# Sub-layer normalisation of the differential attention: order of the Scalar and Vector engine work around the head loop

A Trainium2 kernel in raw Bass, reviewed for correctness before it was run.

## The reference

~~~python
import jax, jax.numpy as jnp
from jax import lax
import numpy as np
import math
D_MODEL = 1024
BATCH = 1
SEQ = 256
DEPTH = 2
N_META = 16
HEAD_DIM = 64
A_Q_HEADS = D_MODEL // HEAD_DIM
A_KV_HEADS = A_Q_HEADS // 4
IDX_HEADS = 8
IDX_DIM = 64
B_HEADS = D_MODEL // HEAD_DIM
D_FF = 4 * D_MODEL
BLOCK = 128
TOPK_MAX = 256
ROPE_THETA = 10000.0
EPS = 1e-6
N_A = DEPTH // 2
N_B = DEPTH - N_A
A_Q_W = A_Q_HEADS * HEAD_DIM
A_KV_W = A_KV_HEADS * HEAD_DIM
IDX_Q_W = IDX_HEADS * IDX_DIM
A_SPLITS = (A_Q_W, A_Q_W + A_KV_W, A_Q_W + 2 * A_KV_W,
            A_Q_W + 2 * A_KV_W + IDX_Q_W, A_Q_W + 2 * A_KV_W + IDX_Q_W + IDX_DIM)
A_IN_W = A_SPLITS[-1] + IDX_HEADS
B_W = B_HEADS * HEAD_DIM
KV_IN_W = 2 * B_W + B_HEADS
def rms_norm(x, g):
    xf = x.astype(jnp.float32)
    y = xf * lax.rsqrt(jnp.mean(xf * xf, axis=-1, keepdims=True) + EPS)
    return (y * g.astype(jnp.float32)).astype(x.dtype)
def rope_tables(T, dim):
    inv = 1.0 / (ROPE_THETA ** (jnp.arange(0, dim, 2, dtype=jnp.float32) / dim))
    ang = jnp.arange(T, dtype=jnp.float32)[:, None] * inv[None, :]
    return jnp.cos(ang), jnp.sin(ang)
def rope(x, cos, sin):
    x1, x2 = jnp.split(x, 2, axis=-1)
    c = cos[None, :, None, :]
    s = sin[None, :, None, :]
    return jnp.concatenate([x1 * c - x2 * s, x1 * s + x2 * c], axis=-1).astype(x.dtype)
def sq_relu_mlp(x, w1, w2):
    h = jax.nn.relu(x @ w1)
    return (h * h) @ w2
def dsa_attention(h, w_in, q_gain, k_gain, w_out, cos, sin, topk):
    B, T, _ = h.shape
    R = A_Q_HEADS // A_KV_HEADS
    nblk = T // BLOCK
    q, k, v, qi, ki, wi = jnp.split(h @ w_in, list(A_SPLITS), axis=-1)
    q = rope(rms_norm(q.reshape(B, T, A_Q_HEADS, HEAD_DIM), q_gain), cos, sin)
    k = rope(rms_norm(k.reshape(B, T, A_KV_HEADS, HEAD_DIM), k_gain), cos, sin)
    v = v.reshape(B, T, A_KV_HEADS, HEAD_DIM)
    qi = rope(qi.reshape(B, T, IDX_HEADS, IDX_DIM), cos, sin)
    ki = rope(ki[:, :, None, :], cos, sin)[:, :, 0, :]
    wi = wi.astype(jnp.float32) * (IDX_HEADS ** -0.5 * IDX_DIM ** -0.5)
    qb = q.reshape(B, nblk, BLOCK, A_KV_HEADS, R, HEAD_DIM)
    qib = qi.reshape(B, nblk, BLOCK, IDX_HEADS, IDX_DIM)
    wib = wi.reshape(B, nblk, BLOCK, IDX_HEADS)
    key_pos = jnp.arange(T)
    scale = HEAD_DIM ** -0.5
    def per_seq(args):
        qb_s, qib_s, wib_s, k_s, v_s, ki_s = args
        def per_block(bargs):
            blk, q_blk, qi_blk, w_blk = bargs
            qpos = blk * BLOCK + jnp.arange(BLOCK)
            causal = key_pos[None, :] <= qpos[:, None]
            logits = jnp.einsum('qhd,sd->qhs', qi_blk, ki_s,
                                preferred_element_type=jnp.float32)
            score = jnp.einsum('qh,qhs->qs', w_blk, jax.nn.relu(logits))
            score = jnp.where(causal, score, -jnp.inf)
            _, idx = lax.top_k(score, topk)
            valid = idx <= qpos[:, None]
            k_sel = k_s[idx]
            v_sel = v_s[idx]
            s = jnp.einsum('qgrd,qkgd->qgrk', q_blk, k_sel,
                           preferred_element_type=jnp.float32) * scale
            s = jnp.where(valid[:, None, None, :], s, -jnp.inf)
            p = jax.nn.softmax(s, axis=-1).astype(v_s.dtype)
            return jnp.einsum('qgrk,qkgd->qgrd', p, v_sel)
        return lax.map(per_block, (jnp.arange(nblk), qb_s, qib_s, wib_s))
    o = lax.map(per_seq, (qb, qib, wib, k, v, ki))
    return o.reshape(B, T, A_Q_W) @ w_out
def shared_kv(h, w_kv, f_bias, k_gain):
    B, T, _ = h.shape
    k, v, fl = jnp.split(h @ w_kv, [B_W, 2 * B_W], axis=-1)
    k = rms_norm(k.reshape(B, T, B_HEADS, HEAD_DIM), k_gain)
    v = v.reshape(B, T, B_HEADS, HEAD_DIM)
    log_f = jax.nn.log_sigmoid(fl.astype(jnp.float32) + f_bias.astype(jnp.float32))
    c = jnp.cumsum(log_f, axis=1).transpose(0, 2, 1)
    return k, v, c
def fox_attention(h, w_q, q_gain, w_out, k, v, c):
    B, T, _ = h.shape
    q = rms_norm((h @ w_q).reshape(B, T, B_HEADS, HEAD_DIM), q_gain)
    scale = HEAD_DIM ** -0.5
    outs = []
    for blk in range(T // BLOCK):
        q0, q1 = blk * BLOCK, (blk + 1) * BLOCK
        s = jnp.einsum('bqhd,bshd->bhqs', q[:, q0:q1], k[:, :q1],
                       preferred_element_type=jnp.float32) * scale
        decay = c[:, :, q0:q1, None] - c[:, :, None, :q1]
        causal = jnp.arange(q0, q1)[:, None] >= jnp.arange(q1)[None, :]
        s = jnp.where(causal, s + decay, -jnp.inf)
        p = jax.nn.softmax(s, axis=-1).astype(v.dtype)
        outs.append(jnp.einsum('bhqs,bshd->bqhd', p, v[:, :q1]))
    o = jnp.concatenate(outs, axis=1)
    return o.reshape(B, T, B_W) @ w_out
def first_inputs(seed: int = 0) -> dict:
    key = jax.random.key(seed)
    ks = jax.random.split(key, 18)
    def dense(k, shape, fan_in, scale=1.0):
        return jax.random.normal(k, shape, jnp.float32) * (scale * fan_in ** -0.5)
    def gain(k, shape):
        return 1.0 + 0.02 * jax.random.normal(k, shape, jnp.float32)
    kv_kv = dense(ks[11], (D_MODEL, 2 * B_W), D_MODEL)
    kv_f = dense(ks[17], (D_MODEL, B_HEADS), D_MODEL, 0.25)
    return {
        "x": jax.random.normal(ks[0], (BATCH, SEQ, D_MODEL), jnp.float32),
        "meta_tokens": jax.random.normal(ks[1], (N_META, D_MODEL), jnp.float32),
        "attn_norm": gain(ks[2], (DEPTH, D_MODEL)),
        "mlp_norm": gain(ks[3], (DEPTH, D_MODEL)),
        "mlp_w1": dense(ks[4], (DEPTH, D_MODEL, D_FF), D_MODEL),
        "mlp_w2": dense(ks[5], (DEPTH, D_FF, D_MODEL), D_FF),
        "a_w_in": dense(ks[6], (N_A, D_MODEL, A_IN_W), D_MODEL),
        "a_q_gain": gain(ks[7], (N_A, HEAD_DIM)),
        "a_k_gain": gain(ks[8], (N_A, HEAD_DIM)),
        "a_w_out": dense(ks[9], (N_A, A_Q_W, D_MODEL), A_Q_W),
        "kv_norm": gain(ks[10], (D_MODEL,)),
        "kv_w": jnp.concatenate([kv_kv, kv_f], axis=1),
        "kv_f_bias": jax.random.uniform(ks[12], (B_HEADS,), jnp.float32, 1.0, 4.0),
        "kv_k_gain": gain(ks[13], (HEAD_DIM,)),
        "b_w_q": dense(ks[14], (N_B, D_MODEL, B_W), D_MODEL),
        "b_q_gain": gain(ks[15], (N_B, HEAD_DIM)),
        "b_w_out": dense(ks[16], (N_B, B_W, D_MODEL), B_W),
    }
def first_block(x, meta_tokens, attn_norm, mlp_norm, mlp_w1, mlp_w2,
              a_w_in, a_q_gain, a_k_gain, a_w_out,
              kv_norm, kv_w, kv_f_bias, kv_k_gain,
              b_w_q, b_q_gain, b_w_out):
    B, S, D = x.shape
    T = S + N_META
    Tp = -(-T // BLOCK) * BLOCK
    meta = jnp.broadcast_to(meta_tokens.astype(x.dtype)[None], (B, N_META, D))
    h = jnp.concatenate([meta, x], axis=1)
    h = jnp.pad(h, ((0, 0), (0, Tp - T), (0, 0)))
    cos, sin = rope_tables(Tp, HEAD_DIM)
    topk = min(TOPK_MAX, S // 4)
    shared = None
    for i in range(DEPTH):
        hn = rms_norm(h, attn_norm[i])
        if i < N_A:
            h = h + dsa_attention(hn, a_w_in[i], a_q_gain[i], a_k_gain[i], a_w_out[i],
                                  cos, sin, topk)
        else:
            if i == N_A:
                shared = shared_kv(rms_norm(h, kv_norm), kv_w, kv_f_bias, kv_k_gain)
            j = i - N_A
            h = h + fox_attention(hn, b_w_q[j], b_q_gain[j], b_w_out[j],
                                  shared[0], shared[1], shared[2])
        h = h + sq_relu_mlp(rms_norm(h, mlp_norm[i]), mlp_w1[i], mlp_w2[i])
    return h[:, N_META:N_META + S]
N_MIXERS = 2
N_CONV_LAYERS = (DEPTH + N_MIXERS - 1) // N_MIXERS
N_ATTN_LAYERS = DEPTH // N_MIXERS
CONV_WIDTH = 3
ATT_HEADS = 8
ATT_HEAD_DIM = D_MODEL // (2 * ATT_HEADS)
Q_BLOCK = 128
PEER_HEADS = 8
PEER_KEYS = 128
PEER_N_EXPERTS = PEER_KEYS * PEER_KEYS
PEER_TOPK = 16
PEER_QK_DIM = 256
PEER_HALF = PEER_QK_DIM // 2
PEER_CHUNK = 128
DEEPNORM_ALPHA = (2.0 * DEPTH) ** 0.25
DEEPNORM_BETA = (8.0 * DEPTH) ** -0.25
LN_EPS = 1e-5
def layer_norm(x, g, b):
    xf = x.astype(jnp.float32)
    mu = jnp.mean(xf, axis=-1, keepdims=True)
    var = jnp.mean(jnp.square(xf - mu), axis=-1, keepdims=True)
    return ((xf - mu) * lax.rsqrt(var + LN_EPS)).astype(x.dtype) * g + b
def rms_norm_2(x, g):
    xf = x.astype(jnp.float32)
    return (xf * lax.rsqrt(jnp.mean(xf * xf, axis=-1, keepdims=True) + LN_EPS)).astype(x.dtype) * g
def ada_mod(c, w, b):
    m = jax.nn.silu(c) @ w + b
    shift, scale, gate = jnp.split(m, 3, axis=-1)
    return shift[:, None, :], 1.0 + scale[:, None, :], 1.0 + gate[:, None, :]
def lambda_init_fn(layer_idx):
    return 0.8 - 0.6 * math.exp(-0.3 * layer_idx)
def short_conv_mixer(h, w_in, conv_w, w_out):
    S = h.shape[1]
    gb, gc, xv = jnp.split(h @ w_in, 3, axis=-1)
    z = gc * xv
    zp = jnp.pad(z, ((0, 0), (CONV_WIDTH - 1, 0), (0, 0)))
    zc = conv_w[0] * zp[:, 0:S] + conv_w[1] * zp[:, 1:S + 1] + conv_w[2] * zp[:, 2:S + 2]
    return (gb * zc) @ w_out
def diff_attention(h, w_qkv, lam, subln_g, w_o, lambda_init):
    B, S, _ = h.shape
    H, dh = ATT_HEADS, ATT_HEAD_DIM
    q, k, v = jnp.split(h @ w_qkv, 3, axis=-1)
    q = q.reshape(B, S, H, 2, dh) * (dh ** -0.5)
    k = k.reshape(B, S, H, 2, dh)
    v = v.reshape(B, S, H, 2 * dh)
    lam_f = lam.astype(jnp.float32)
    lam_full = (jnp.exp(jnp.sum(lam_f[0] * lam_f[1])) - jnp.exp(jnp.sum(lam_f[2] * lam_f[3]))
                + lambda_init)
    slopes = 2.0 ** (-(8.0 / H) * jnp.arange(1, H + 1, dtype=jnp.float32))
    kpos = jnp.arange(S)
    nb = S // Q_BLOCK
    qb = q.reshape(B, nb, Q_BLOCK, H, 2, dh).transpose(1, 0, 2, 3, 4, 5)
    def block(args):
        qblk, bi = args
        qpos = bi * Q_BLOCK + jnp.arange(Q_BLOCK)
        s = jnp.einsum('bqhpd,bkhpd->bhpqk', qblk, k).astype(jnp.float32)
        dist = (qpos[:, None] - kpos[None, :]).astype(jnp.float32)
        s = s - slopes[None, :, None, None, None] * dist
        s = jnp.where(dist >= 0, s, -jnp.inf)
        p = jax.nn.softmax(s, axis=-1)
        a = p[:, :, 0] - lam_full * p[:, :, 1]
        return jnp.einsum('bhqk,bkhe->bqhe', a.astype(v.dtype), v)
    o = lax.map(block, (qb, jnp.arange(nb)))
    o = o.transpose(1, 0, 2, 3, 4).reshape(B, S, H, 2 * dh)
    o = rms_norm_2(o, subln_g) * (1.0 - lambda_init)
    return o.reshape(B, S, H * 2 * dh) @ w_o
def peer_ffn(h, w_q, sub_keys, u, v):
    B, S, D = h.shape
    T = B * S
    hc = h.reshape(T // PEER_CHUNK, PEER_CHUNK, D)
    def chunk(xc):
        q = (xc @ w_q).reshape(PEER_CHUNK, PEER_HEADS, 2, PEER_HALF)
        s = jnp.einsum('thpd,pnd->thpn', q, sub_keys).astype(jnp.float32)
        sv, si = lax.top_k(s, PEER_TOPK)
        cand_s = (sv[:, :, 0, :, None] + sv[:, :, 1, None, :]).reshape(
            PEER_CHUNK, PEER_HEADS, PEER_TOPK * PEER_TOPK)
        cand_i = (si[:, :, 0, :, None] * PEER_KEYS + si[:, :, 1, None, :]).reshape(
            PEER_CHUNK, PEER_HEADS, PEER_TOPK * PEER_TOPK)
        top_s, pos = lax.top_k(cand_s, PEER_TOPK)
        idx = jnp.take_along_axis(cand_i, pos, axis=-1)
        g = jax.nn.softmax(top_s, axis=-1).astype(xc.dtype)
        act = jax.nn.gelu(jnp.einsum('td,thkd->thk', xc, u[idx]), approximate=False)
        return jnp.einsum('thk,thkd->td', g * act, v[idx])
    return lax.map(chunk, hc).reshape(B, S, D)
def second_inputs(seed: int = 0) -> dict:
    key = jax.random.key(seed)
    ks = jax.random.split(key, 20)
    D = D_MODEL
    nrm = jax.random.normal
    f32 = jnp.float32
    x = nrm(ks[0], (BATCH, SEQ, D), f32)
    c = nrm(ks[1], (BATCH, D), f32)
    ada_w = nrm(ks[2], (DEPTH, 2, D, 3 * D), f32) * (0.1 * D ** -0.5)
    ada_b = nrm(ks[3], (DEPTH, 2, 3 * D), f32) * 0.02
    ln_g = 1.0 + 0.02 * nrm(ks[4], (DEPTH, 2, D), f32)
    ln_b = 0.02 * nrm(ks[5], (DEPTH, 2, D), f32)
    val_scale = jnp.concatenate([jnp.ones((2 * D,), f32), jnp.full((D,), DEEPNORM_BETA, f32)])
    conv_w_in = nrm(ks[6], (N_CONV_LAYERS, D, 3 * D), f32) * (D ** -0.5) * val_scale
    conv_w = nrm(ks[7], (N_CONV_LAYERS, CONV_WIDTH, D), f32) * (CONV_WIDTH ** -0.5)
    conv_w_out = nrm(ks[8], (N_CONV_LAYERS, D, D), f32) * (D ** -0.5) * DEEPNORM_BETA
    attn_w_qkv = nrm(ks[9], (N_ATTN_LAYERS, D, 3 * D), f32) * (D ** -0.5) * val_scale
    attn_lambda = 0.1 * nrm(ks[10], (N_ATTN_LAYERS, 4, ATT_HEAD_DIM), f32)
    attn_subln_g = 1.0 + 0.02 * nrm(ks[11], (N_ATTN_LAYERS, 2 * ATT_HEAD_DIM), f32)
    attn_w_o = nrm(ks[12], (N_ATTN_LAYERS, D, D), f32) * (D ** -0.5) * DEEPNORM_BETA
    peer_w_q = nrm(ks[13], (DEPTH, D, PEER_HEADS * PEER_QK_DIM), f32) * (D ** -0.5)
    peer_sub_keys = nrm(ks[14], (DEPTH, 2, PEER_KEYS, PEER_HALF), f32) * (PEER_HALF ** -0.5)
    peer_u = nrm(ks[15], (DEPTH, PEER_N_EXPERTS, D), f32) * (D ** -0.5) * DEEPNORM_BETA
    peer_v = nrm(ks[16], (DEPTH, PEER_N_EXPERTS, D), f32) * (PEER_HEADS ** -0.5) * DEEPNORM_BETA
    return {"x": x, "c": c, "ada_w": ada_w, "ada_b": ada_b, "ln_g": ln_g, "ln_b": ln_b,
            "conv_w_in": conv_w_in, "conv_w": conv_w, "conv_w_out": conv_w_out,
            "attn_w_qkv": attn_w_qkv, "attn_lambda": attn_lambda,
            "attn_subln_g": attn_subln_g, "attn_w_o": attn_w_o,
            "peer_w_q": peer_w_q, "peer_sub_keys": peer_sub_keys,
            "peer_u": peer_u, "peer_v": peer_v}
def second_block(x, c, ada_w, ada_b, ln_g, ln_b, conv_w_in, conv_w, conv_w_out,
              attn_w_qkv, attn_lambda, attn_subln_g, attn_w_o,
              peer_w_q, peer_sub_keys, peer_u, peer_v):
    for i in range(DEPTH):
        j = i // N_MIXERS
        shift, scale, gate = ada_mod(c, ada_w[i, 0], ada_b[i, 0])
        h = x * scale + shift
        if i % N_MIXERS == 0:
            f = short_conv_mixer(h, conv_w_in[j], conv_w[j], conv_w_out[j])
        else:
            f = diff_attention(h, attn_w_qkv[j], attn_lambda[j], attn_subln_g[j],
                               attn_w_o[j], lambda_init_fn(i))
        x = layer_norm(DEEPNORM_ALPHA * x + gate * f, ln_g[i, 0], ln_b[i, 0])
        shift, scale, gate = ada_mod(c, ada_w[i, 1], ada_b[i, 1])
        h = x * scale + shift
        f = peer_ffn(h, peer_w_q[i], peer_sub_keys[i], peer_u[i], peer_v[i])
        x = layer_norm(DEEPNORM_ALPHA * x + gate * f, ln_g[i, 1], ln_b[i, 1])
    return x
def setup_inputs(seed=0):
    out = dict(first_inputs(seed))
    for name, value in second_inputs(seed + 1).items():
        if name != "x":
            out[name + "_2"] = value
    return out
def reference(
    x, meta_tokens, attn_norm, mlp_norm, mlp_w1, mlp_w2, a_w_in, a_q_gain, a_k_gain, a_w_out,
    kv_norm, kv_w, kv_f_bias, kv_k_gain, b_w_q, b_q_gain, b_w_out, c_2, ada_w_2, ada_b_2,
    ln_g_2, ln_b_2, conv_w_in_2, conv_w_2, conv_w_out_2, attn_w_qkv_2, attn_lambda_2,
    attn_subln_g_2, attn_w_o_2, peer_w_q_2, peer_sub_keys_2, peer_u_2, peer_v_2,
):
    x = first_block(
        x, meta_tokens, attn_norm, mlp_norm, mlp_w1, mlp_w2, a_w_in, a_q_gain, a_k_gain,
        a_w_out, kv_norm, kv_w, kv_f_bias, kv_k_gain, b_w_q, b_q_gain, b_w_out,
    )
    return second_block(
        x, c_2, ada_w_2, ada_b_2, ln_g_2, ln_b_2, conv_w_in_2, conv_w_2, conv_w_out_2,
        attn_w_qkv_2, attn_lambda_2, attn_subln_g_2, attn_w_o_2, peer_w_q_2, peer_sub_keys_2,
        peer_u_2, peer_v_2,
    )
_drawn_inputs = setup_inputs
def setup_inputs(seed=0):
    import zlib
    import numpy as np
    out = dict(_drawn_inputs(seed))
    spreads = {}
    factors = {'a_q_gain': 8.0,
     'a_k_gain': 8.0,
     'kv_norm': 6.09,
     'kv_k_gain': 8.0,
     'b_q_gain': 8.0,
     'attn_subln_g_2': 23.29}
    for name, (base, spread) in spreads.items():
        noise = np.random.default_rng([zlib.crc32(name.encode()), seed]).standard_normal(out[name].shape)
        drawn = base * np.exp(spread * noise) if base else spread * noise
        out[name] = __import__('jax').numpy.asarray(drawn.astype(out[name].dtype))
    for name, factor in factors.items():
        out[name] = (out[name] * factor).astype(out[name].dtype)
    return out
~~~

## The kernel before

This version deadlocked:

~~~text
DeadlockException: Deadlock detected!
simulate(): machine quiescent with 9 timeline(s) still parked — deadlock:
  core 0 I-4588: parked on SemWait { wait: SyncWait { sync_type: semaphore, id: 195, ant_name: Some("d_ptc"), wait_mode: sem_ge_imm, wait_value: Some(9), wait_reg: None }, receive_overhead_ns: 12 }
  core 0 I-6204: parked on SemWait { wait: SyncWait { sync_type: semaphore, id: 199, ant_name: Some("d_ssd"), wait_mode: sem_ge_imm, wait_value: Some(1), wait_reg: None }, receive_overhead_ns: 8 }
  core 0 I-6206: parked on DeviceAcquire { device: Engine { engine: Activation, component: WAIT_STAGE }, role: OTHER, parts: DeviceParts { mask: 65535, mode: 0 } }
  core 0 I-663: parked on SemWait { wait: SyncWait { sync_type: semaphore, id: 169, ant_name: Some("idx_ready"), wait_mode: sem_ge_imm, wait_value: Some(3), wait_reg: None }, receive_overhead_ns: 8 }
  core 0 I-8770: parked on SemWait { wait: SyncWait { sync_type: semaphore, id: 192, ant_name: Some("d_exp"), wait_mode: sem_ge_imm, wait_value: Some(22), wait_reg: None }, receive_overhead_ns: 7 }
  core 0 I-8772: parked on DeviceAcquire { device: Engine { engine: DVE, component: WAIT_STAGE }, role: OTHER, parts: DeviceParts { mask: 65535, mode: 0 } }
  core 0 I-8773: parked on DeviceAcquire { device: Engine { engine: DVE, component: WAIT_STAGE }, role: OTHER, parts: DeviceParts { mask: 65535, mode: 0 } }
[cut]
~~~

Parts that the change does not touch are left out, as marked.

~~~python
import math
from contextlib import ExitStack
import numpy as np
import concourse.bass as bass
from concourse import mybir
F32 = mybir.dt.float32
U32 = mybir.dt.uint32
ALU = mybir.AluOpType
ACT = mybir.ActivationFunctionType
AX = mybir.AxisListType
P = 128
D = 1024
KC = D // P
SEQ = 256
N_META = 16
T = SEQ + N_META
FF = 4 * D
HD = 64
HEADS = 16
TILE_N = 512
CPT = TILE_N // P
EPS = 1e-6
LN_EPS = 1e-5
NEG = -1.0e30
GONE = -3.0e38
TOPK = 64
IDX_HEADS = 8
ALPHA = (2.0 * 2) ** 0.25
LAM_INIT = 0.8 - 0.6 * math.exp(-0.3)
A_HEADS = 8
PEER_HEADS = 8
PEER_KEYS = 128
PK = 16
N_EXPERTS = PEER_KEYS * PEER_KEYS
SLOTS = PEER_HEADS * PK
RING = 8
GRP = 4
ROWS = [(0, N_META), (N_META, P), (N_META + P, P)]
G_KI, G_QI, G_KV, G_Q = 0, 1, 2, 3
G_AOUT = 5
G_W1 = [7, 32]
G_W2 = [15, 40]
G_F, G_BK, G_BV, G_BQ, G_BOUT = 23, 24, 26, 28, 30
G_CONV, G_COUT = 48, 54
G_QKV, G_WO = 60, 66
G_PQ = [56, 68]
N_TILES = 72
VEC = {}
# ... lines 49 to 56 left out
N_VEC = _vec_layout()
TAB = {}
# ... lines 59 to 65 left out
N_TAB = _tab_layout()
def build(nc, xT_in, w_stream, ada_w, tab_in, vec_in, alibi_in, subkeys, experts, lam_in, subln_in, out):
    ctx = ExitStack()
    with ctx:
        def sb(name, shape, dt=F32):
            return ctx.enter_context(nc.sbuf_tensor(name, shape, dt))
        def sem(name):
            return ctx.enter_context(nc.semaphore(name))
# ... lines 74 to 83 left out
        ARENA = 33 * 1024
        arena = sb("arena", [P, ARENA])
        banks = [ctx.enter_context(nc.psum_tensor(f"bank{i}", [P, TILE_N], F32)) for i in range(8)]
# ... lines 87 to 106 left out
        FIRST = first.at[0]
        sqT = first(KC, T)
        ATT = first.at[0]
# ... lines 110 to 147 left out
        RINGN = RING * 2 * D
# ... lines 149 to 213 left out
        def table(name):
            at, n = TAB[name]
            return tab[:, at:at + n]
        def vcol(name, i=0, n=1):
            at, _ = VEC[name]
            return vec[:, at + i:at + i + n]
# ... lines 220 to 282 left out
        def _(pool):
# ... lines 284 to 286 left out
            def ada_chunk(p, s, load):
# ... lines 288 to 294 left out
                nc.gpsimd.tensor_tensor(ada_prod[:, 0:4], ada_prod[:, 0:4], ada_prod[:, 4:8],
                                        ALU.add).then_inc(pool_seq, 1)
                pool.wait_ge(pool_seq, 4 * n + 2)
                nc.gpsimd.tensor_tensor(ada_prod[:, 0:2], ada_prod[:, 0:2], ada_prod[:, 2:4],
                                        ALU.add).then_inc(pool_seq, 1)
                pool.wait_ge(pool_seq, 4 * n + 3)
                nc.gpsimd.tensor_tensor(ada_acc[:, bass.ds(n, 1)].rearrange("p a n -> p (a n)"), ada_prod[:, 0],
                                        ada_prod[:, 1], ALU.add).then_inc(pool_seq, 1)
                pool.wait_ge(pool_seq, 4 * n + 4)
            with pool.Fori(0, 23) as p:
# ... lines 305 to 332 left out
        def _(pe):
# ... lines 334 to 350 left out
            def attention(layer):
# ... lines 352 to 395 left out
                N = len(items)
# ... lines 397 to 558 left out
            pe.wait_ge(hn_ready, 32)
            normed_chunks(G_BQ, 8, SEQ, lambda kc: hT[:, kc, N_META:T])
            pe.wait_ge(pair_done, 5 + 16)
            pe.wait_ge(c_ready, 1)
            attention(1)
            pe.wait_ge(ot_copied, 10)
            out_proj(G_BOUT, SEQ, lambda kc: hT[:, kc, N_META:T], 16)
            norm_sums(3, N_META)
            mlp(1, N_META)
# ... lines 568 to 580 left out
            def peer_layer(layer):
# ... lines 582 to 588 left out
                for x in range(4):
                    g = G_PQ[layer] + x
                    tile_landed(g)
                    for c in range(CPT):
                        if x:
                            pe.wait_ge(pq_copied, 16 * layer + 4 * (x - 1) + c + 1)
                        chunk(g, c, banks[c][:, 0:SEQ], lambda kc: hT[:, kc, 0:SEQ])
                pe.wait_ge(sk_landed, 16 * (layer + 1))
                for t in range(2):
# ... lines 598 to 634 left out
            pe.wait_ge(mod_ready, 8)
            h2 = lambda kc: hT[:, kc, 0:SEQ]
            for x in range(6):
                tile_landed(G_CONV + x)
# ... lines 639 to 645 left out
            for x in range(2):
                tile_landed(G_COUT + x)
                for c in range(CPT):
# ... lines 649 to 651 left out
                    else:
                        pe.wait_ge(xn_ready, c + 1)
                    chunk(G_COUT + x, c, banks[c][:, 0:SEQ], lambda kc: zcT[:, kc])
            layer_norm(0)
            peer_layer(0)
# ... lines 657 to 664 left out
            for x in range(2):
                g = G_QKV + 4 + x
                tile_landed(g)
                for t in range(2):
                    pe.wait_ge(d_qk, 12 + 2 * x + t + 1)
                    rows(g, 0, TILE_N, banks[2 * x + t][:, :], lambda kc: hT[:, kc, t * P:(t + 1) * P], 2)
            pe.wait_ge(d_qk, 16)
            pe.wait_ge(d_v, 4)
# ... lines 673 to 690 left out
            def d_values(n):
                r, h = items_d[n]
                pe.wait_ge(d_ptc, n + 1)
                if h == 0 and r:
                    pe.wait_ge(d_oc, 2 * r)
                for kt in range(r + 1):
                    last = mm(banks[h // 4][:, (h % 4) * P:(h % 4 + 1) * P], d_at[:, n % 2, kt * P:(kt + 1) * P],
                              dv[:, kt, h * P:(h + 1) * P], start=kt == 0, stop=kt == r)
                last.then_inc(d_pvd, 1)
            N = len(items_d)
# ... lines 701 to 707 left out
            for r in range(2):
# ... lines 709 to 711 left out
                for c in range(KC):
                    last = nc.tensor.transpose(banks[6 + c // 4][:, (c % 4) * P:(c % 4 + 1) * P],
                                               d_o2[:, r, c * P:(c + 1) * P], ident)
                    if c % 4 == 3:
                        last.then_inc(ot_done, 1)
# ... lines 717 to 727 left out
        def _(act):
            af = nc.scalar.activation
            seq = [0]
            def link(ins):
# ... lines 732 to 734 left out
            def norm_root(i, n0):
                if i:
                    act.wait_ge(res_done, 8 * i)
                af(sqT[:, :, n0:T], xT[:, :, n0:T], ACT.Square).then_inc(sq_ready, 1)
                act.wait_ge(ss_ready, i + 1)
                af(rt[:, 0, 0:T - n0], banks[4][:, 0:T - n0], ACT.Sqrt, scale=1.0 / D,
                   bias=vcol("eps", 0)).then_inc(rt_ready, 1)
            def copy_turned(layer):
                n = 0 if layer == 0 else 6
# ... lines 744 to 750 left out
            def attention(layer):
                items = items_a if layer == 0 else items_b
                base = 0 if layer == 0 else len(items_a)
                for n in range(len(items)):
                    if n < len(items):
# ... lines 756 to 759 left out
                        if n >= 4:
                            act.wait_ge(pt_done, base + n - 3)
                        af(att_p[0:nq, n % 4, 0:w], att_sm[0:nq, n % 4, 0:w], ACT.Exp, scale=HD ** -0.5 if layer == 0 else 1.0,
                           bias=att_nmx[0:nq, r, i:i + 1], accum_out=att_sum[0:nq, r, i:i + 1]).then_inc(exp_done, 1)
            def relus(layer, n):
                g0 = G_W1[layer]
                def two(p, s, wait):
                    for c in range(CPT):
                        act.wait_ge(lin_done, p * (2 * CPT) + (CPT * (g0 + s) + c + 1))
                        if wait:
                            act.wait_ge(h1_done, p * (2 * CPT) + (32 * layer + CPT * (s - 1) + c + 1))
                        af(relu_buf[:, c, 0:n], banks[c][:, 0:n], ACT.Relu).then_inc(relu_done, 1)
                two(0, 0, False)
                two(0, 1, True)
# ... lines 774 to 776 left out
            act.wait_ge(const_landed, 64)
            af(c_silu[:, :], vcol("c", 0, KC), ACT.Silu).then_inc(silu_done, 1)
            norm_root(0, 0)
            act.wait_ge(lin_done, CPT * G_KI + 4)
            nc.scalar.mul(wiA, banks[2][:, 0:16], IDX_HEADS ** -0.5 * HD ** -0.5).then_inc(wi_ready, 1)
            def pair_squares(n, g, b):
                act.wait_ge(lin_done, CPT * g + b + 1)
                if n >= 2:
                    act.wait_ge(pair_ss, n - 1)
                link(af(sq_pair[:, n % 2, 0], banks[b][:, 0:T], ACT.Square))
                act.wait_ge(lin_done, CPT * g + b + 2)
                af(sq_pair[:, n % 2, 1], banks[b + 1][:, 0:T], ACT.Square).then_inc(pair_sq, 1)
            def pair_root(n, w, scale, eps):
                act.wait_ge(pair_ss, n + 1)
                if n >= 2:
                    act.wait_ge(pair_done, n - 1)
                af(rt[:, n % 2, 0:w], banks[4 + (n % 2 if n < 5 else (n - 5) % 2)][:, 0:w], ACT.Sqrt, scale=scale,
                   bias=vcol("eps", eps)).then_inc(pair_rt, 1)
            pair_squares(0, G_KV, 0)
            for r, (q0, nq) in enumerate(ROWS):
# ... lines 797 to 800 left out
            for n in range(2 * IDX_HEADS):
                w = sum(ROWS[1 + n // IDX_HEADS])
                act.wait_ge(logit_done, n + 1)
                if n >= 2:
                    act.wait_ge(logit_used, n - 1)
                af(reluA[:, n % 2, 0:w], banks[4 + n % 4][:, 0:w], ACT.Relu).then_inc(logit_relu, 1)
            for n in range(1, 5):
                pair_squares(n, G_Q + (n - 1) // 2, 2 * ((n - 1) % 2))
# ... lines 809 to 816 left out
            act.wait_ge(lin_done, CPT * G_F + CPT)
            link(af(fz[0:16, 1], banks[0][0:16, 0:T], ACT.Abs, bias=vcol("f_bias")[0:16]))
            af(fz[0:16, 0], banks[0][0:16, 0:T], ACT.Identity, bias=vcol("f_bias")[0:16]).then_inc(fz_done, 1)
            link(af(fz[0:16, 2], fz[0:16, 1], ACT.Exp, scale=-1.0))
            af(fz[0:16, 2], fz[0:16, 2], ACT.Ln, bias=ones[0:16, 0:1]).then_inc(fln_done, 1)
            def chunk_square(n, g, c, w):
                act.wait_ge(lin_done, CPT * g + c + 1)
                if n >= 2:
                    act.wait_ge(pair_ss, 5 + n - 1)
                af(sq_k[:, n % 2, 0:w], banks[c][:, 0:w], ACT.Square).then_inc(pair_sq, 1)
            def chunk_roots(g0, n0, w, scale, eps):
                for x in range(8):
                    chunk_square(n0 + x, g0 + x // CPT, x % CPT, w)
                    if x >= 1:
                        pair_root(5 + n0 + x - 1, w, scale, eps)
                pair_root(5 + n0 + 7, w, scale, eps)
            chunk_roots(G_BK, 0, T, 1.0 / HD, 0)
            for x in range(2):
# ... lines 835 to 842 left out
            def layer_norm(i):
                act.wait_ge(xc_done, i + 1)
                af(sq2T[:, :, :], xnT[:, :, :], ACT.Square).then_inc(sq2_done, 1)
                act.wait_ge(var_done, i + 1)
                af(rt[:, 0, 0:SEQ], banks[5][:, 0:SEQ], ACT.Sqrt, bias=vcol("eps", 2)).then_inc(rt2_done, 1)
            def peer_layer(layer):
                for t in range(2):
# ... lines 850 to 856 left out
                for t in range(2):
# ... lines 858 to 863 left out
                    if t == 0:
                        act.wait_ge(ts_shift, 2 * layer + t + 1)
                        af(ts_, ts_, ACT.Exp).then_inc(ts_exp, 1)
                act.wait_ge(ts_shift, 2 * layer + 2)
                af(ts_, ts_, ACT.Exp).then_inc(ts_exp, 1)
                for t in range(2):
                    base = SLOTS * (2 * layer + t)
                    def step(k, q, lag):
                        if q is not None:
                            act.wait_ge(dot_done, k * RING + (base + GRP * q + GRP))
                            af(gel8[:, GRP * q:GRP * q + GRP], act8[:, GRP * q:GRP * q + GRP], ACT.Gelu).then_inc(gelu_done, 1)
                        if lag is not None:
                            kk, qq, reuse = lag
# ... lines 877 to 895 left out
            for c in range(16):
                act.wait_ge(lin_done, CPT * G_CONV + c + 1)
                dst = gbT[:, c] if c < 8 else gcT[:, c - 8]
                nc.scalar.copy(dst, banks[c % CPT][:, 0:SEQ]).then_inc(conv_copied, 1)
            layer_norm(0)
            act.dma_start(skT, subkeys[0]).then_inc(sk_landed, 16)
            peer_layer(0)
            layer_norm(1)
            act.wait_ge(ln_done, 16)
            act.dma_start(lam4, lam_in).then_inc(lam_landed, 16)
            act.dma_start(subln, subln_in).then_inc(lam_landed, 16)
            act.wait_ge(lam_sum, 1)
            af(lexp, lsum, ACT.Exp).then_inc(lam_exp, 1)
            for c in range(16):
                act.wait_ge(lin_done, CPT * G_QKV + c + 1)
                dst = dq[:, c] if c < 8 else dk[:, c - 8]
                nc.scalar.copy(dst, banks[c % CPT][:, 0:SEQ]).then_inc(d_qk, 1)
            for x in range(2):
                for t in range(2):
                    act.wait_ge(lin_done, CPT * (G_QKV + 4 + x) + 2 * t + 2)
                    nc.scalar.copy(dv[:, t, x * TILE_N:(x + 1) * TILE_N], banks[2 * x + t][:, :]).then_inc(d_v, 1)
            N = len(items_d)
            for n in range(N + 2):
                if n < N:
                    r, h = items_d[n]
                    w = (r + 1) * P
                    for p in range(2):
                        k = 2 * n + p
                        act.wait_ge(d_nm, k + 1)
                        if n >= 2:
                            act.wait_ge(d_ad, n - 1)
                        af(d_p[:, k % 4, 0:w], d_sm[:, k % 4, 0:w], ACT.Exp, bias=d_nmx[:, k:k + 1],
                           accum_out=d_sum[:, k:k + 1]).then_inc(d_exp, 1)
                if n >= 2:
                    x = n - 2
                    r, h = items_d[x]
                    w = (r + 1) * P
                    act.wait_ge(d_ptd, x + 1)
                    if x >= 2:
                        act.wait_ge(d_pvd, x - 1)
                    nc.scalar.copy(d_at[:, x % 2, 0:w], banks[6 + x % 2][:, 0:w]).then_inc(d_ptc, 1)
                    if h == A_HEADS - 1:
                        act.wait_ge(d_pvd, x + 1)
                        for b in range(2):
                            nc.scalar.copy(d_o[:, r, b * TILE_N:(b + 1) * TILE_N], banks[b][:, :]).then_inc(d_oc, 1)
                        act.wait_ge(d_oc, 2 * r + 2)
                        af(d_o2[:, r], d_o[:, r], ACT.Square).then_inc(d_sqd, 1)
                        act.wait_ge(d_ssd, r + 1)
                        af(d_rt[:, r], d_ss[:, r], ACT.Sqrt, scale=1.0 / P, bias=vcol("eps", 2)).then_inc(d_rtd, 1)
            for r in range(2):
                for b in range(2):
                    act.wait_ge(ot_done, 10 + 2 * r + b + 1)
                    src = banks[6 + b][:, :].rearrange("p (c q) -> p c q", c=4)
                    nc.scalar.copy(hT[:, 4 * b:4 * b + 4, r * P:(r + 1) * P], src).then_inc(ot_copied, 1)
            layer_norm(2)
            act.dma_start(skT, subkeys[1]).then_inc(sk_landed, 16)
            peer_layer(1)
            layer_norm(3)
        @block.vector
        def _(dve):
            v = nc.vector
            seq = [0]
            def link(ins):
                seq[0] += 1
                ins.then_inc(dve_seq, 1)
                dve.wait_ge(dve_seq, seq[0])
            def mark(ins):
                seq[0] += 1
                ins.then_inc(dve_seq, 1)
            def settle():
                dve.wait_ge(dve_seq, seq[0])
            def norm_scale(i, n0, outs):
                dve.wait_ge(rt_ready, i + 1)
                w = T - n0
                link(v.reciprocal(rinv[:, 0, 0:w], rt[:, 0, 0:w]))
                for dst, name, off in outs:
                    for c in range(KC):
                        v.scalar_tensor_tensor(dst[:, c, n0:T], xT[:, c, n0:T], vcol(name, off + c), rinv[:, 0, 0:w],
                                               ALU.mult, ALU.mult).then_inc(hn_ready, 1)
            def rope(a, b, out_a, out_b, done):
                cos, sin = table("cos"), table("sin")
                mark(v.tensor_tensor(rope_t[:, 0], a, cos, ALU.mult))
                mark(v.tensor_tensor(rope_t[:, 1], b, sin, ALU.mult))
                mark(v.tensor_tensor(rope_t[:, 2], a, sin, ALU.mult))
                mark(v.tensor_tensor(rope_t[:, 3], b, cos, ALU.mult))
                settle()
                mark(v.tensor_tensor(out_a, rope_t[:, 0], rope_t[:, 1], ALU.subtract))
                v.tensor_tensor(out_b, rope_t[:, 2], rope_t[:, 3], ALU.add).then_inc(done, 1)
            def residual(g0, n0, last_of_tile):
                for x in range(2):
                    for c in range(CPT):
                        g = g0 + x * last_of_tile + last_of_tile - 1
                        dve.wait_ge(lin_done, CPT * g + c + 1)
                        k = CPT * x + c
                        v.tensor_tensor(xT[:, k, n0:T], banks[c][:, 0:T - n0], xT[:, k, n0:T], ALU.add).then_inc(res_done, 1)
            def attention(layer):
                items = items_a if layer == 0 else items_b
                base = 0 if layer == 0 else len(items_a)
                for n in range(len(items) + 3):
                    if n < len(items):
# ... lines 996 to 999 left out
                        if n >= 4:
                            dve.wait_ge(exp_done, base + n - 3)
                        bias = maskA[:, r - 1, 0:w] if layer == 0 and r else causal[0:nq, T - w if r else T - P:(T - P + N_META) if r == 0 else T]
                        v.tensor_tensor_reduce(att_sm[0:nq, n % 4, 0:w], banks[2 + n % 4][0:nq, 0:w], bias, 1.0, -3.0e38,
                                               ALU.add, ALU.max, att_mx[0:nq, r, i:i + 1]).then_inc(sm_done, 1)
                        dve.wait_ge(sm_done, base + n + 1)
                        v.tensor_scalar(att_nmx[0:nq, r, i:i + 1], att_mx[0:nq, r, i:i + 1],
# ... lines 1007 to 1017 left out
                    if n >= 3:
# ... lines 1019 to 1021 left out
                        if i == HEADS - 1:
                            dve.wait_ge(pv_done, base + x + 1)
                            link(v.reciprocal(att_rs[0:nq, r], att_sum[0:nq, r]))
                            for b in range(2):
                                inv = att_rs[0:nq, r]
                                if layer == 0:
                                    inv = inv.rearrange("p (j g) -> p g j", g=4)[:, 2 * b:2 * b + 2]
                                    inv = inv.unsqueeze(3).to_broadcast([nq, 2, 4, HD])
                                    dst = att_o[layer][0:nq, r, b * TILE_N:(b + 1) * TILE_N].rearrange("p (g j d) -> p g j d", g=2, j=4)
                                    src = banks[b][0:nq, :].rearrange("p (g j d) -> p g j d", g=2, j=4)
                                else:
                                    inv = inv[:, 8 * b:8 * b + 8].unsqueeze(2).to_broadcast([nq, 8, HD])
                                    dst = att_o[layer][0:nq, r, b * TILE_N:(b + 1) * TILE_N].rearrange("p (h d) -> p h d", h=8)
                                    src = banks[b][0:nq, :].rearrange("p (h d) -> p h d", h=8)
# ... lines 1036 to 1060 left out
            def pair_norm(n, b, gain, out_a, out_b):
                dve.wait_ge(pair_rt, n + 1)
                link(v.reciprocal(rinv[:, 1], rt[:, n % 2]))
                mark(v.scalar_tensor_tensor(pairn[:, 0], banks[b][:, 0:T], vcol(gain, 0), rinv[:, 1], ALU.mult, ALU.mult))
                link(v.scalar_tensor_tensor(pairn[:, 1], banks[b + 1][:, 0:T], vcol(gain, 1), rinv[:, 1], ALU.mult, ALU.mult))
                rope(pairn[:, 0], pairn[:, 1], out_a, out_b, pair_done)
                dve.wait_ge(pair_done, n + 1)
# ... lines 1068 to 1070 left out
            for n in range(2 * IDX_HEADS):
# ... lines 1072 to 1077 left out
                v.scalar_tensor_tensor(scoreA[:, r - 1, 0:w], reluA[:, n % 2, 0:w], wiA[:, 8 * (r - 1) + h:8 * (r - 1) + h + 1],
                                       before, ALU.mult, ALU.add).then_inc(logit_used, 1)
            dve.wait_ge(logit_used, 2 * IDX_HEADS)
            for r in (1, 2):
# ... lines 1082 to 1086 left out
                link(v.tensor_scalar(maskA[:, r - 1, 0:w], s, GONE / 2, NEG, ALU.is_gt, ALU.mult))
                link(v.tensor_tensor(maskA[:, r - 1, 0:w], maskA[:, r - 1, 0:w], causal[:, T - w:T], ALU.add))
            for n in range(1, 5):
                pair_norm(n, 2 * ((n - 1) % 2), "gain_q", qA[:, 2 * n - 2], qA[:, 2 * n - 1])
# ... lines 1091 to 1099 left out
            link(v.tensor_tensor(fz[0:16, 3], fz[0:16, 3], fz[0:16, 2], ALU.subtract))
            v.tensor_tensor_scan(cT[0:16], ones[0:16, 0:T], fz[0:16, 3], 0.0, ALU.mult, ALU.add).then_inc(c_ready, 1)
            def chunk_norms(n0, w, gain, dst):
                for x in range(8):
# ... lines 1104 to 1106 left out
                    link(v.reciprocal(rinv[:, 1, 0:w], rt[:, n % 2, 0:w]))
                    v.scalar_tensor_tensor(dst[:, x], banks[x % CPT][:, 0:w], vcol(gain), rinv[:, 1, 0:w], ALU.mult,
                                           ALU.mult).then_inc(pair_done, 1)
            chunk_norms(0, T, "gain_bk", kB)
# ... lines 1111 to 1117 left out
            flat = adaM[:, :, :].rearrange("p m n -> p (m n)")
            link(v.tensor_tensor(flat, banks[4][:, 0:96], vcol("ada_b", 0, 96), ALU.add))
            link(v.tensor_scalar(adaM[:, :, 8:24], adaM[:, :, 8:24], 1.0, None, ALU.add))
            dve.wait_ge(res_done, 32)
            def modulate(i, xa):
                for c in range(KC):
                    v.tensor_scalar(hT[:, c, 0:SEQ], x2[:, c], adaM[:, i, 8 + c:9 + c], adaM[:, i, c:c + 1], ALU.mult,
                                    ALU.add).then_inc(mod_ready, 1)
            def layer_norm(i):
                dve.wait_ge(xn_ready, (8, 24, 32, 48)[i])
                dve.wait_ge(mean_done, i + 1)
                mean = banks[4][:, 0:SEQ].unsqueeze(1).to_broadcast([P, KC, SEQ])
                v.tensor_tensor(xnT, xnT, mean, ALU.subtract).then_inc(xc_done, 1)
                dve.wait_ge(rt2_done, i + 1)
                link(v.reciprocal(rinv[:, 0, 0:SEQ], rt[:, 0, 0:SEQ]))
                dve.wait_ge(xc_done, i + 1)
                for c in range(KC):
                    mark(v.scalar_tensor_tensor(xnT[:, c], xnT[:, c], vcol("ln_g", 8 * i + c), rinv[:, 0, 0:SEQ], ALU.mult,
                                                ALU.mult))
                settle()
                for c in range(KC):
                    v.tensor_scalar(x2[:, c], xnT[:, c], vcol("ln_b", 8 * i + c), None, ALU.add).then_inc(ln_done, 1)
                dve.wait_ge(ln_done, 8 * i + 8)
            def mixer_residual(i, g0, n_before):
                link(v.tensor_scalar(xaT, x2, ALPHA, None, ALU.mult))
                for k in range(KC):
                    dve.wait_ge(lin_done, CPT * g0 + k + 1)
                    v.scalar_tensor_tensor(xnT[:, k], banks[k % CPT][:, 0:SEQ], adaM[:, i, 16 + k:17 + k], xaT[:, k],
                                           ALU.mult, ALU.add).then_inc(xn_ready, 1)
            def top16(src, n, width, vals, inds):
                for c in range(n):
# ... lines 1149 to 1161 left out
            def peer_select(layer, t):
# ... lines 1163 to 1167 left out
                link(v.tensor_tensor(cand.rearrange("p h (i j) -> p h i j", i=PK),
                                     halves[:, :, 0].unsqueeze(3).to_broadcast(shape),
                                     halves[:, :, 1].unsqueeze(2).to_broadcast(shape), ALU.add))
                if t:
                    dve.wait_ge(ts_exp, 2 * layer + 1)
                top16(cand, PEER_HEADS, PK * PK, ts_, pos)
                inds = sif.rearrange("p (h s) k -> p h s k", s=2)
                iota = table("iota16").unsqueeze(1).unsqueeze(1).to_broadcast(shape)
                for s, e in ((0, e0), (1, e1)):
                    if s == 0:
# ... lines 1178 to 1180 left out
                    link(v.tensor_copy(posf, posi))
                    link(v.tensor_tensor(eq, posf.unsqueeze(3).to_broadcast(shape), iota, ALU.is_equal))
                    link(v.tensor_tensor(eq, eq, inds[:, :, s].unsqueeze(2).to_broadcast(shape), ALU.mult))
                    link(v.tensor_reduce(e, eq, AX.X, ALU.add))
                link(v.scalar_tensor_tensor(posf, e0, float(PEER_KEYS), e1, ALU.mult, ALU.add))
                v.tensor_copy(idx[:, t].rearrange("p (h k) -> p h k", h=PEER_HEADS), posf).then_inc(idx_ready, 1)
                link(v.tensor_copy(gsum, ts_[:, :, 0:1].rearrange("p h a -> p (h a)")))
                v.tensor_tensor(ts_, ts_, gsum.unsqueeze(2).to_broadcast([P, PEER_HEADS, PK]), ALU.subtract).then_inc(ts_shift, 1)
                dve.wait_ge(ts_exp, 2 * layer + t + 1)
                link(v.tensor_reduce(gsum, ts_, AX.X, ALU.add))
                link(v.reciprocal(ginv, gsum))
                v.tensor_tensor(gate[:, t].rearrange("p (h k) -> p h k", h=PEER_HEADS), ts_,
                                ginv.unsqueeze(2).to_broadcast([P, PEER_HEADS, PK]), ALU.mult).then_inc(sc_used, 1)
                dve.wait_ge(sc_used, 2 * layer + t + 1)
            def peer_layer(layer):
# ... lines 1196 to 1202 left out
                for t in range(2):
                    base = SLOTS * (2 * layer + t)
                    def dots(k, q):
                        for r in range(GRP * q, GRP * q + GRP):
                            dve.wait_ge(g_landed[r], k * 16 + (16 * (base // RING) + 16))
                            v.tensor_tensor_reduce(g_ring[:, r, 0:D], g_ring[:, r, 0:D], hrow[:, t], 1.0, 0.0, ALU.mult, ALU.add,
                                                   act8[:, r:r + 1]).then_inc(dot_done, 1)
                    def gates(k, q):
# ... lines 1211 to 1225 left out
                for t in range(2):
                    for k in range(KC):
                        dve.wait_ge(ft_done, 4 * layer + 2 * t + k // 4 + 1)
                        v.scalar_tensor_tensor(xnT[:, k, t * P:(t + 1) * P],
                                               banks[4 + 2 * t + k // 4][:, (k % 4) * P:(k % 4 + 1) * P],
                                               adaM[:, i, 16 + k:17 + k], xa2[:, k, t * P:(t + 1) * P], ALU.mult,
                                               ALU.add).then_inc(xn_ready, 1)
            modulate(0, True)
            link(v.memset(zT[:, :, 0:2], 0.0))
# ... lines 1235 to 1239 left out
            for c in range(KC):
                mark(v.tensor_scalar(zcT[:, c], zT[:, c, 0:SEQ], vcol("conv_w", c), None, ALU.mult))
            for tap in (1, 2):
                settle()
                for c in range(KC):
                    mark(v.scalar_tensor_tensor(zcT[:, c], zT[:, c, tap:tap + SEQ], vcol("conv_w", 8 * tap + c), zcT[:, c],
                                                ALU.mult, ALU.add))
            settle()
            for c in range(KC):
                v.tensor_tensor(zcT[:, c], zcT[:, c], gbT[:, c], ALU.mult).then_inc(conv_ready, 1)
            mixer_residual(0, G_COUT, 0)
            layer_norm(0)
            peer_layer(0)
            layer_norm(1)
            modulate(2, True)
            dve.wait_ge(lam_landed, 32)
            link(v.tensor_tensor(lprod, lam4.rearrange("p (a b) d -> p a b d", b=2)[:, :, 0],
                                 lam4.rearrange("p (a b) d -> p a b d", b=2)[:, :, 1], ALU.mult))
            v.tensor_reduce(lsum, lprod, AX.X, ALU.add).then_inc(lam_sum, 1)
            link(v.tensor_scalar(sublns, subln, 1.0 - LAM_INIT, None, ALU.mult))
            dve.wait_ge(lam_exp, 1)
            link(v.tensor_tensor(lneg, lexp[:, 1:2], lexp[:, 0:1], ALU.subtract))
            link(v.tensor_scalar(lneg, lneg, -LAM_INIT, None, ALU.add))
            N = len(items_d)
            for n in range(N + 2):
                if n < N:
                    r, h = items_d[n]
                    w = (r + 1) * P
                    for p in range(2):
                        k = 2 * n + p
                        dve.wait_ge(d_s, k + 1)
                        if k >= 4:
                            dve.wait_ge(d_exp, k - 3)
                        v.tensor_tensor_reduce(d_sm[:, k % 4, 0:w], banks[2 + k % 4][:, 0:w], alibi[:, h, SEQ - w:SEQ],
                                               HD ** -0.5, -3.0e38, ALU.add, ALU.max, d_mx[:, k:k + 1]).then_inc(d_smd, 1)
                        dve.wait_ge(d_smd, k + 1)
                        v.tensor_scalar(d_nmx[:, k:k + 1], d_mx[:, k:k + 1], -1.0, None, ALU.mult).then_inc(d_nm, 1)
                if 1 <= n < N + 1:
                    x = n - 1
                    r, h = items_d[x]
                    w = (r + 1) * P
                    k = 2 * x
                    dve.wait_ge(d_exp, k + 2)
                    link(v.reciprocal(d_rs[:, k:k + 2], d_sum[:, k:k + 2]))
                    mark(v.tensor_scalar(d_a0[:, x % 2, 0:w], d_p[:, k % 4, 0:w], d_rs[:, k:k + 1], None, ALU.mult))
                    link(v.tensor_tensor(d_lr[:, k:k + 1], d_rs[:, k + 1:k + 2], lneg, ALU.mult))
                    if x >= 2:
                        dve.wait_ge(d_ptd, x - 1)
                    v.scalar_tensor_tensor(d_a[:, x % 2, 0:w], d_p[:, (k + 1) % 4, 0:w], d_lr[:, k:k + 1], d_a0[:, x % 2, 0:w],
                                           ALU.mult, ALU.add).then_inc(d_ad, 1)
            for r in range(2):
                dve.wait_ge(d_sqd, r + 1)
                v.tensor_reduce(d_ss[:, r], d_o2[:, r].rearrange("p (h e) -> p h e", h=A_HEADS), AX.X, ALU.add).then_inc(d_ssd, 1)
                dve.wait_ge(d_rtd, r + 1)
                link(v.reciprocal(d_ri[:, r], d_rt[:, r]))
                o = d_o[:, r].rearrange("p (h e) -> p h e", h=A_HEADS)
                link(v.tensor_tensor(o, o, d_ri[:, r].unsqueeze(2).to_broadcast([P, A_HEADS, P]), ALU.mult))
                v.tensor_tensor(d_o2[:, r].rearrange("p (h e) -> p h e", h=A_HEADS), o,
                                sublns.unsqueeze(1).to_broadcast([P, A_HEADS, P]), ALU.mult).then_inc(d_on, 1)
            mixer_residual(2, G_WO, 0)
            layer_norm(2)
            peer_layer(1)
            layer_norm(3)
def _chunked(a):
    a = np.asarray(a).reshape(-1, KC, P)
    return a.transpose(2, 0, 1).reshape(P, -1)
def _tiles(w):
    k, n = w.shape
    w = w.reshape(k // D, KC, P, n // TILE_N, TILE_N)
    return w.transpose(3, 0, 2, 1, 4).reshape(-1, P, KC, TILE_N)
def _constants():
    tab = np.zeros((P, N_TAB), np.float32)
    def put(name, a):
        at, n = TAB[name]
        tab[:a.shape[0], at:at + n] = a
    part = np.arange(P)
    put("ident", np.eye(P, dtype=np.float32))
    put("ones", np.ones((P, T), np.float32))
    put("ones_mean", np.full((P, P), 1.0 / D, np.float32))
    put("block32", (part[:, None] // 32 == part[None, :] // 32).astype(np.float32))
    put("block64", (part[:, None] // 64 == part[None, :] // 64).astype(np.float32))
    inv = np.float32(1.0) / (np.float32(10000.0) ** (np.arange(0, HD, 2, dtype=np.float32) / np.float32(HD)))
    ang = np.arange(T, dtype=np.float32)[None, :] * inv.astype(np.float32)[part % 32][:, None]
    put("cos", np.cos(ang))
    put("sin", np.sin(ang))
    key, q = np.arange(T)[None, :], part[:, None] + N_META + P
    put("causal", np.where(key <= q, 0.0, NEG).astype(np.float32))
    put("iota16", np.tile(np.arange(PK, dtype=np.float32), (P, 1)))
    put("negsel", -np.eye(16, dtype=np.float32))
    dist = (part[:, None] + P - np.arange(SEQ)[None, :]).astype(np.float32)
    slopes = 2.0 ** (-(8.0 / A_HEADS) * np.arange(1, A_HEADS + 1, dtype=np.float32))
    alibi = np.where(dist >= 0, -dist[:, None] * slopes[None, :, None].transpose(0, 1, 2) * HD ** 0.5 if False else 0, 0)
    alibi = np.stack([np.where(dist >= 0, -s * dist * np.float32(HD ** 0.5), NEG) for s in slopes], 1).astype(np.float32)
    return tab, alibi
def kernel(**inputs):
    import concourse.bacc as bacc
    from concourse.bass_utils import run_bass_kernel_spmd
    i = {k: np.asarray(a) for k, a in inputs.items()}
    f32 = np.float32
    a_in = i["a_w_in"][0]
    wq, wk, wv, wqi, wki, wwi = np.split(a_in, [1024, 1280, 1536, 2048, 2112], axis=1)
    def halves(w, heads):
        w = w.reshape(D, -1, 2, HD // 2)[:, heads]
        return [w[:, :, s].reshape(D, -1) for s in (0, 1)]
    def pad(*parts):
# ... lines 1345 to 1370 left out
    for name, src in (("gain_q", "a_q_gain"), ("gain_k", "a_k_gain")):
        put(name, np.tile(i[src][0].reshape(2, 32).T, (4, 1)))
    put("gain_bk", np.tile(i["kv_k_gain"], 2)[:, None])
    put("gain_bq", np.tile(i["b_q_gain"][0], 2)[:, None])
    put("conv_w", _chunked(i["conv_w_2"][0]))
    put("c", _chunked(i["c_2"]))
    put("f_bias", i["kv_f_bias"][:, None])
    vec[:, VEC["eps"][0]:VEC["eps"][0] + 3] = [EPS, HD * EPS, LN_EPS]
    tab, alibi = _constants()
    tokens = np.concatenate([i["meta_tokens"], i["x"][0]], axis=0)
    arrays = {
# ... lines 1382 to 1390 left out
        "lam_in": np.tile(i["attn_lambda_2"][0][None], (P, 1, 1)),
        "subln_in": np.tile(i["attn_subln_g_2"][0][None], (P, 1)),
# ... lines 1393 to 1395 left out
    d = {k: nc.dram_tensor(k, a.shape, F32, kind="ExternalInput").ap() for k, a in arrays.items()}
    out = nc.dram_tensor("outT", (P, KC, SEQ), F32, kind="ExternalOutput").ap()
# ... lines 1398 to 1402 left out
~~~

## The change

The differential attention runs sixteen items, two query tiles of eight heads each, through a software pipeline across the tensor, Scalar and Vector engines. The per-head RMS norm of its output is now taken after that pipeline has drained. Inside the loop the Scalar engine only evacuates each finished query tile to `d_o`. After the loop it squares both tiles, the Vector engine reduces both, the Scalar engine takes both roots, and the Vector engine scales both and releases them to the output transposes.

~~~diff
--- before.py
+++ after.py
@@ -937,12 +937,14 @@
                     if h == A_HEADS - 1:
                         act.wait_ge(d_pvd, x + 1)
                         for b in range(2):
                             nc.scalar.copy(d_o[:, r, b * TILE_N:(b + 1) * TILE_N], banks[b][:, :]).then_inc(d_oc, 1)
-                        act.wait_ge(d_oc, 2 * r + 2)
-                        af(d_o2[:, r], d_o[:, r], ACT.Square).then_inc(d_sqd, 1)
-                        act.wait_ge(d_ssd, r + 1)
-                        af(d_rt[:, r], d_ss[:, r], ACT.Sqrt, scale=1.0 / P, bias=vcol("eps", 2)).then_inc(d_rtd, 1)
+            for r in range(2):
+                act.wait_ge(d_oc, 2 * r + 2)
+                af(d_o2[:, r], d_o[:, r], ACT.Square).then_inc(d_sqd, 1)
+            for r in range(2):
+                act.wait_ge(d_ssd, r + 1)
+                af(d_rt[:, r], d_ss[:, r], ACT.Sqrt, scale=1.0 / P, bias=vcol("eps", 2)).then_inc(d_rtd, 1)
             for r in range(2):
                 for b in range(2):
                     act.wait_ge(ot_done, 10 + 2 * r + b + 1)
                     src = banks[6 + b][:, :].rearrange("p (c q) -> p c q", c=4)
@@ -1286,16 +1288,18 @@
                     if x >= 2:
                         dve.wait_ge(d_ptd, x - 1)
                     v.scalar_tensor_tensor(d_a[:, x % 2, 0:w], d_p[:, (k + 1) % 4, 0:w], d_lr[:, k:k + 1], d_a0[:, x % 2, 0:w],
                                            ALU.mult, ALU.add).then_inc(d_ad, 1)
+            heads = lambda a: a.rearrange("p (h e) -> p h e", h=A_HEADS)
             for r in range(2):
                 dve.wait_ge(d_sqd, r + 1)
-                v.tensor_reduce(d_ss[:, r], d_o2[:, r].rearrange("p (h e) -> p h e", h=A_HEADS), AX.X, ALU.add).then_inc(d_ssd, 1)
+                v.tensor_reduce(d_ss[:, r], heads(d_o2[:, r]), AX.X, ALU.add).then_inc(d_ssd, 1)
+            for r in range(2):
                 dve.wait_ge(d_rtd, r + 1)
                 link(v.reciprocal(d_ri[:, r], d_rt[:, r]))
-                o = d_o[:, r].rearrange("p (h e) -> p h e", h=A_HEADS)
-                link(v.tensor_tensor(o, o, d_ri[:, r].unsqueeze(2).to_broadcast([P, A_HEADS, P]), ALU.mult))
-                v.tensor_tensor(d_o2[:, r].rearrange("p (h e) -> p h e", h=A_HEADS), o,
+                link(v.tensor_tensor(heads(d_o[:, r]), heads(d_o[:, r]),
+                                     d_ri[:, r].unsqueeze(2).to_broadcast([P, A_HEADS, P]), ALU.mult))
+                v.tensor_tensor(heads(d_o2[:, r]), heads(d_o[:, r]),
                                 sublns.unsqueeze(1).to_broadcast([P, A_HEADS, P]), ALU.mult).then_inc(d_on, 1)
             mixer_residual(2, G_WO, 0)
             layer_norm(2)
             peer_layer(1)
~~~

## The check

The check is the build for the chip, then a run in the instruction-level simulator with its race detector on. The run must end, and the outputs must be finite and agree with the reference within bounds. The ways it can end:

A. it passes
B. a data race: two accesses to the same memory (SBUF, PSUM or DRAM) that nothing orders, a PSUM bank conflict among them
C. a semaphore race: a wait that different increments can meet, or an increment or clear that is not ordered with a wait and can change what the wait sees
D. deadlock or hang: instructions wait on each other for ever, whether the build finds the cycle, the simulator stops, or the run times out
E. NaN or inf turns up in an output or on the way
F. wrong values: finite, but they differ from the reference by more than the check allows
G. a read of memory that was never written or still holds another tile's data, or an access out of bounds
H. the build refuses the kernel: no space, an operand or instruction that the hardware rules do not allow, or a check of the builder such as low-precision accumulation
I. the chip stops the program with an error

## The review, before the run

**The old cycle.** The Scalar engine sat at `act.wait_ge(d_ssd, r + 1)` in its trip n=9 (x=7). At that point `d_exp` stood at 20. The Vector engine produces `d_ssd` only after its own loop, and it was waiting for `d_exp` 22 (x=10). The new code removes that wait from the loop.

**Tile boundary.** At n=9 the Scalar engine waits `d_pvd` 8, copies banks 0 and 1, and raises `d_oc` to 2. It then goes on to the exps of item 10, which release the Vector engine. The tensor engine's `d_values(8)` needs `d_ptc` 9, given at Scalar trip 10, and `d_oc` 2. Both now arrive. The old log shows every earlier wait passing.

**End of the loop.** Trip n=17 handles x=15, waits `d_pvd` 16, and raises `d_oc` to 4. The Vector engine's last work is x=15 at n=16, which needs `d_exp` 32. All 32 exps are issued by Scalar trip 15.

**The new tail.** The chain is:
- squares raise `d_sqd` to 1 and 2;
- both reductions raise `d_ssd` to 1 and 2;
- both roots raise `d_rtd` to 1 and 2;
- both scalings raise `d_on` to 1 and 2.

Each stage waits only on the stage before it. The Scalar engine turns to `ot_done` 11 only after both roots, and neither root depends on the transposes. No cycle remains. Each of these semaphores has one producing engine, so no wait can be met by the wrong increment.

**Buffers in the tail.**
- `d_o[:, r]`: the Scalar copies are followed by `act.wait_ge(d_oc, 2 * r + 2)` before the square. The Vector engine overwrites it in place only after `d_sqd` and `d_rtd`. Safe.
- `d_o2[:, r]`: written by the square and reduced after `d_sqd`. It is overwritten after `d_rtd`, which follows `d_ssd`, and read by the tensor engine for the transposes. The wait before those transposes is in omitted lines.
- `d_ss`, `d_rt`, `d_ri`: indexed by r and ordered by `d_ssd`, `d_rtd` and `link`.
- Banks 0 and 1: item 8 cannot start until `d_oc` 2, so reader and writer do not overlap.
- Banks 6 and 7: items 14 and 15 are copied out before `d_values(15)` runs, since that waits `d_ptc` 16. Reuse for r=1 depends on an omitted wait on `ot_copied`.
- PSUM groups: four heads share a bank, but each group closes before the next starts. A start flag clears written bits and not data (Trainium skill, "PSUM — Partial Sum Buffer"), so finished heads survive.

**Counts downstream.**
- `ot_done` and `ot_copied` stand at 6 + 4 = 10 before this layer, which matches `10 + 2 * r + b + 1`.
- `xn_ready` goes 8, 24, 32, 48, as `layer_norm` expects.
- Tiles 66 and 67 give `lin_done` 4·66 + k + 1.
- The second PEER pass offsets its counts by multiples of `layer`, such as `2 * layer + t`, or by `base`, so its waits continue the first pass.

**Numerics.**
- `(s + alibi) * HD ** -0.5` with the bias premultiplied by `HD ** 0.5` gives the reference score.
- The slice `SEQ - w:SEQ` gives the right distances for both tiles.
- `lneg` is minus the full lambda.
- The root uses ss/128 plus `LN_EPS`, and the gain carries `1 - LAM_INIT`.
- Both squares cover a fully written `d_o`. The lambda `heads` keeps the shapes of the views it replaces.

**Least trusted place.** The code after this point could not have run in the deadlocked version: the output projection, the third and fourth layer norms, the second PEER pass and the store. One place there is `v.tensor_scalar(xaT, x2, ALPHA, None, ALU.mult)` in `mixer_residual(2, ...)`. It runs while the tensor engine may still be transposing `d_o2[:, 1]`. It is safe only if `xaT` does not share arena space with `d_o2`, and the layout is not shown. The final values are also unconfirmed by the deadlocked run, and two levels of top-k make them sensitive. Most of the remaining code repeats routines that have already run for the first layer.

A 52%, B 14%, C 3%, D 7%, E 3%, F 14%, G 4%, H 2%, I 1%.

Forecast: A

## The result

The version passed the check.

## Why

**The cycle that was cut.** In code order on the Scalar engine, `act.wait_ge(d_ssd, r + 1)` stood in trip n=9 (x=7, the first item with `h == A_HEADS - 1`), ahead of the exps of item 10. Ten items of two exps had been issued, so `d_exp` could reach 20.

In code order on the Vector engine, the wait `dve.wait_ge(d_exp, k + 2)` for x=10 asks for 22 in trip n=11. The `tensor_reduce` that raises `d_ssd` comes only after that whole loop. The Scalar engine waited for the reduction, and the Vector engine waited for the exps of item 10.

The earlier log shows both ends: waits for `d_ssd` 1 and for `d_exp` 22. The `d_ptc` 9 waiter is downstream, because the copy for x=8 is in Scalar trip n=10. In the new version the wait follows the loop, and the run ends.

**What had to stay inside.** The copies to `d_o` remain in the loop. `d_values(8)` has h=0 and r=1, so it waits `d_oc` 2 before it and the later items write banks 0 and 1 again. Had the copies moved out too, the Scalar engine could not have got past x=10, which needs `d_ptd` 11 and then `d_pvd` 9; the second comes only from `d_values(8)`. The tensor engine would have stood at `d_values(8)`, waiting for copies that come later in Scalar order. That variant was not run.

**The tail.** Squares, reductions, roots and scalings follow each other through `d_sqd`, `d_ssd`, `d_rtd` and `d_on`. Each wait looks back to an earlier stage. The `ot_done` copies come after both roots. Placed before the roots they would close a new cycle, since the transposes read what the scalings behind `d_on` write and those scalings need `d_rtd` (not run; the tensor engine's wait for `d_on` is in omitted lines).

**Buffers.**
- `act.wait_ge(d_oc, 2 * r + 2)` orders each square after the two copies that fill its `d_o[:, r]`. For r=1 the value is 4, reached at x=15. Without it the square for r=1 would read `d_o` with no wait after its copies.
- `d_o2[:, r]` is overwritten only after `d_rtd` r+1. The root behind that count waited `d_ssd` r+1, the completion of the reduction that reads `d_o2[:, r]`.
- `link` puts a wait between the reciprocal into `d_ri[:, r]` and its use, and between the in-place product and the next read. The Trainium skill, "VectorE: DVE Perf Modes", says the pipeline flush alone does not make a read after a write on that engine safe.
- `d_ss`, `d_rt` and `d_ri` are indexed by r, so splitting the loop over r shares no scratch between the two tiles.

**After the tail.** `link(v.tensor_scalar(xaT, x2, ALPHA, None, ALU.mult))` has no wait on the transposes of `d_o2`. The pass with the race detector on means no unordered conflict was reported there.

**Not settled.** The arena layout and the tensor engine's waits before the transposes are left out, so that `xaT` is disjoint from `d_o2` cannot be read from the print. It is inferred from the pass, because no printed wait would order that write after the transposes. The margin to the error bound is not shown. The deadlocked run never checked values, so nothing separates the numerics of this change from those of the rest of the kernel.

## On a chip

The Sqrt and Exp tables can move near ties in the top-k selections against the reference; the Trainium skill, "ScalarE: Activation LUTs", gives measured errors of up to 58 and 165 ULP over [1,2). No chip run is shown.

## The review in hindsight

The forecast was right. The step that decided it was to place both ends of the old cycle by trip. "At that point `d_exp` stood at 20" and "it was waiting for `d_exp` 22 (x=10)" follow from the loop bounds and agree with the log. The review then asked of each wait in the new tail whether its producer comes earlier, including that "neither root depends on the transposes".

It also saw that `d_values(8)` needs `d_oc` 2, which shows why the copies had to stay in the loop.

One sentence claims too much. "The old log shows every earlier wait passing" holds for the waits ahead of each parked instruction on its own engine, but the log is cut and prints seven of nine timelines. The counts the review names were worked out separately, but part of the tensor engine's loop is in omitted lines, so for its `d_s` and `d_ptd` the review had only that log.

The review stated openly that the safety of `xaT` beside `d_o2` depended on a layout not shown. The result is consistent with it being safe, and since no printed wait orders the two, disjoint memory is the likely reason.

## What to carry to other kernels

When one engine's wait sits inside a software pipeline loop, check that the awaited increment does not come after the other engine's loop; if it does, see whether that loop still needs work this engine issues later. When such work is moved past the loop, keep inside whatever frees a buffer for later trips, here the copies out of banks 0 and 1. Then follow the new tail stage by stage and confirm that every wait looks back to an increment that an earlier stage gives.
